# A change to a kernel

A Trainium2 kernel in raw Bass. Each change is traced through the code before it is run; then its result is given, and at the end why.

## The inputs

From the reference program:

~~~python
D_MODEL = 2048
BATCH = 1
SEQ = 512
DEPTH = 1
DEC_BATCH = 1
DEC_SEQ = 64
PAST_LEN = 1024
CHUNK = 64
N_HEADS = D_MODEL // 256
HEAD_DIM = 128
D_ATTN = N_HEADS * HEAD_DIM
D_CONV = D_MODEL // 2
CONV_WIDTH = 31
Q_BLOCK = 128
EPS = 1e-6
D_IN = 4 * D_ATTN + N_HEADS + 3 * D_CONV + 2 * D_MODEL
kernel_name = "fox_conformer_gated_hybrid_stream_step"
_drawn_inputs = setup_inputs
def setup_inputs(seed: int = 0) -> dict:
    key = jax.random.key(seed)
    ks = jax.random.split(key, 24)
    n = jax.random.normal
    D = D_MODEL
    return {
        "x_prompt": n(ks[0], (BATCH, SEQ, D), jnp.float32),
        "x_sample": n(ks[1], (DEC_BATCH, DEC_SEQ, D), jnp.float32),
        "c_prompt": n(ks[2], (BATCH, D), jnp.float32),
        "c_sample": n(ks[3], (DEC_BATCH, D), jnp.float32),
        "cache_k": n(ks[4], (DEPTH, DEC_BATCH, PAST_LEN, N_HEADS, HEAD_DIM), jnp.float32),
        "cache_v": n(ks[5], (DEPTH, DEC_BATCH, PAST_LEN, N_HEADS, HEAD_DIM), jnp.float32),
        "cache_logf": jax.nn.log_sigmoid(3.0 + 0.5 * n(ks[6], (DEPTH, DEC_BATCH, PAST_LEN, N_HEADS), jnp.float32)),
        "state_conv": 0.5 * n(ks[7], (DEPTH, DEC_BATCH, CONV_WIDTH - 1, D_CONV), jnp.float32),
        "w_ada": 0.3 * D ** -0.5 * n(ks[8], (DEPTH, D, 3 * D), jnp.float32),
        "b_ada": 0.02 * n(ks[9], (DEPTH, 3 * D), jnp.float32),
        "norm_g": 1.0 + 0.05 * n(ks[10], (DEPTH, D), jnp.float32),
        "w_in": D ** -0.5 * n(ks[11], (DEPTH, D, D_IN), jnp.float32),
        "b_f": 3.0 + 0.5 * n(ks[12], (DEPTH, N_HEADS), jnp.float32),
        "q_norm_g": 1.0 + 0.05 * n(ks[13], (DEPTH, HEAD_DIM), jnp.float32),
        "k_norm_g": 1.0 + 0.05 * n(ks[14], (DEPTH, HEAD_DIM), jnp.float32),
        "conv_w": CONV_WIDTH ** -0.5 * n(ks[15], (DEPTH, CONV_WIDTH, D_CONV), jnp.float32),
        "conv_b": 0.02 * n(ks[16], (DEPTH, D_CONV), jnp.float32),
        "conv_ln_g": 1.0 + 0.05 * n(ks[17], (DEPTH, D_CONV), jnp.float32),
        "conv_ln_b": 0.02 * n(ks[18], (DEPTH, D_CONV), jnp.float32),
        "w_oa": D_ATTN ** -0.5 * n(ks[19], (DEPTH, D_ATTN, D), jnp.float32),
        "w_ob": D_CONV ** -0.5 * n(ks[20], (DEPTH, D_CONV, D), jnp.float32),
        "w_out": D ** -0.5 * n(ks[21], (DEPTH, D, D), jnp.float32),
    }
def setup_inputs(seed=0):
    import zlib
    import numpy as np
    out = dict(_drawn_inputs(seed))
    spreads = {}
    factors = {'cache_k': 8.0,
     'cache_v': 8.0,
     'cache_logf': 8.0,
     'state_conv': 3.671,
     'q_norm_g': 8.0,
     'conv_b': 8.0,
     'conv_ln_g': 27.187,
     'conv_ln_b': 64.0}
    for name, (base, spread) in spreads.items():
        noise = np.random.default_rng([zlib.crc32(name.encode()), seed]).standard_normal(out[name].shape)
        drawn = base * np.exp(spread * noise) if base else spread * noise
        out[name] = __import__('jax').numpy.asarray(drawn.astype(out[name].dtype))
    for name, factor in factors.items():
        out[name] = (out[name] * factor).astype(out[name].dtype)
    return out
~~~

## The kernel

This version passes the check below. Parts that the changes do not touch are left out, as marked.

~~~python
from contextlib import ExitStack
import concourse.bass as bass
from concourse import mybir
F32 = mybir.dt.float32
F32R = mybir.dt.float32r
ACT = mybir.ActivationFunctionType
ALU = mybir.AluOpType
AX = mybir.AxisListType
P = 128
D = 2048
KT = D // P
NP = 512
NS = 64
T = NP + NS
HC = T // 2
H = 8
PAST = 1024
CT = PAST // P
QB = NP // P
# ... lines 20 to 28 left out
G_PAST = NP
G_NEW = NP + PAST
GW = NP + PAST + NS
UK = 8
UW = UK * P
RING = 4
LEAD = 3
AHEAD = 7
AK = 4
# ... lines 38 to 55 stand in the diff
    with ctx:
        top = [((nc.sbuf_base + 63) // 64) * 64]
        def room(nbytes):
            at = top[0]
            top[0] += (nbytes + 31) // 32 * 32
            return at
        def place(name, shape, at, dt=F32):
            return nc.alloc_sbuf_tensor_at(name, shape, dt, offset=at)
        def sb(name, shape, dt=F32):
            n = 4
            for s in shape[1:]:
                n *= s
            return place(name, shape, room(n), dt)
        TB = T * 4
# ... lines 70 to 72 left out
        ones = sb("ones", [P, P])
        ident = sb("ident", [P, P])
        upto = sb("upto", [P, P])
        after = sb("after", [P, P])
# ... lines 77 to 81 left out
        pick = sb("pick", [4, 2])
        ada_rows = sb("ada_rows", [4, AW])
        b_ada = sb("b_ada", [P, 3 * KT])
        norm_g = sb("norm_g", [P, KT])
        mod = sb("mod", [P, 2 * KT, 2])
        gate = sb("gate", [P, KT, 2])
# ... lines 88 to 96 stand in the diff
        logf = sb("logf", [P, 5, H])
        logf_past = sb("logf_past", [P, CT, H])
# ... lines 99 to 107 left out
        s_at = top[0]
        h_hi = place("h_hi", [P, KT, T], h_hi_at, F32R)
        h_lo = place("h_lo", [P, KT, T], h_lo_at, F32R)
        x_t = place("x_t", [P, KT, T], x_at)
        y_a = place("y_a", [P, H, T], x_at)
        cv = place("cv", [P, H + 1, T], x_at + H * TB)
        yb_hi = place("yb_hi", [P, H, T], h_hi_at, F32R)
        yb_lo = place("yb_lo", [P, H, T], h_hi_at + H * TB, F32R)
        mg_hi = place("mg_hi", [P, KT, T], h_lo_at, F32R)
        mg_lo = place("mg_lo", [P, KT, T], x_at, F32R)
# ... lines 118 to 123 stand in the diff
        vf = sb("vf", [P, T])
        sq = sb("sq", [P, T])
# ... lines 126 to 135 left out
        ext = sb("ext", [P, EXT])
        acc = sb("acc", [P, ACCW])
# ... lines 138 to 143 stand in the diff
        b_at = top[0]
        assert b_at + 4 * TB <= s_m_at
        mu = place("mu", [P, T], b_at)
# ... lines 147 to 157 left out
        ps = ctx.enter_context(nc.psum_tensor("ps", [P, 8, 512], F32))
        g_dram = nc.dram_tensor("g_scratch", [H, GW], F32, kind="Internal").ap()
        gb_dram = nc.dram_tensor("silu_gb_scratch", [H, P, T], F32, kind="Internal").ap()
        m_dram = nc.dram_tensor("sigmoid_m_scratch", [2 * KT, P, T], F32, kind="Internal").ap()
        def sem(name):
            return ctx.enter_context(nc.semaphore(name))
        const_in = sem("const_in")
# ... lines 165 to 167 left out
        zeroed = sem("zeroed")
        w_landed = [sem(f"w_landed{r}") for r in range(RING)]
        hi_ready, lo_ready, w_used = sem("hi_ready"), sem("lo_ready"), sem("w_used")
        tile_evac = sem("tile_evac")
        silu_c = sem("silu_c")
        sqx_ready, sqx_used = sem("sqx_ready"), sem("sqx_used")
# ... lines 174 to 183 stand in the diff
        qkn_ready, k_stored, v_stored = sem("qkn_ready"), sem("k_stored"), sem("v_stored")
        vt_done, vtok_ready = sem("vt_done"), sem("vtok_ready")
# ... lines 186 to 189 left out
        gb_stored, m_stored = sem("gb_stored"), sem("m_stored")
# ... lines 191 to 195 left out
        gb_landed = [sem(f"gb_landed{r}") for r in range(2)]
        yb_ready, ya_hi_ready, ya_lo_ready = sem("yb_ready"), sem("ya_hi_ready"), sem("ya_lo_ready")
        yb_hi_ready, yb_lo_ready = sem("yb_hi_ready"), sem("yb_lo_ready")
        m_landed = [sem(f"m_landed{r}") for r in range(2)]
        gate_ready = sem("gate_ready")
        merged, mg_hi_ready, mg_lo_ready = sem("merged"), sem("mg_hi_ready"), sem("mg_lo_ready")
        c_evac = sem("c_evac")
# ... lines 203 to 206 left out
        def banks(b):
            return ps[:, b:b + 2, 0:HC]
        def halves(ap):
            return ap.rearrange("p (c n) -> p c n", c=2)
        def uses(q):
            return 16 * (q + 1)
        block = ctx.enter_context(nc.Block())
# ... lines 214 to 220 stand in the diff
            for g in range(4):
# ... lines 222 to 227 stand in the diff
            with sp.Fori(0, KT) as g:
# ... lines 229 to 240 stand in the diff
                    load_unit(A0 + A_STEPS * i + u + AHEAD, (u + AHEAD) % RING)
                    if u == 0:
# ... lines 243 to 245 left out
                        sp.dma_start(g_b[:], g_dram[bass.ds(i, 1), :].to_broadcast([P, GW])).then_inc(g_landed, 16)
# ... lines 247 to 263 left out
                    if u == 15:
                        sp.wait_ge(tile_evac, 8 * i + 8)
                        sp.dma_start(gb_dram[i], s_gb[:]).then_inc(gb_stored, 16)
                sp.wait_ge(tile_evac, 8 * i + 9)
                sp.dma_start(m_dram[i], s_m[:]).then_inc(m_stored, 16)
            sp.wait_ge(gb_stored, 16 * H)
            def b_turn(t):
                for u in range(4):
                    sp.wait_ge(lo_ready, B0 + 4 * t + u + AHEAD - RING + 1)
# ... lines 273 to 287 stand in the diff
                for r in range(2):
                    sp.wait_ge(merged, 2 * t)
                    sp.dma_start(m_in[:, r, 0], m_dram[2 * t + r]).then_inc(m_landed[r], 16)
                    sp.dma_start(m_in[:, r, 1], m_dram[2 * t + r + KT]).then_inc(m_landed[r], 16)
                    for u in (2 * r, 2 * r + 1):
                        sp.wait_ge(lo_ready, C0 + 4 * t + u + AHEAD - RING + 1)
# ... lines 294 to 317 left out
        def _(pool):
# ... lines 319 to 331 left out
                               pattern=[[-1, P]], channel_multiplier=1).then_inc(masks_ready, 1)
# ... lines 333 to 338 stand in the diff
                pool.tensor_tensor(ch_sum[:], ch_sum[:], cv[:, i], ALU.add).then_inc(summed, 1)
            pool.wait_ge(centred, 1)
            pool.memset(sq_sum[:], 0.0).then_inc(sq_summed, 1)
            with pool.Fori(0, H) as i:
                pool.wait_ge(sqb_ready, i + 1)
                pool.wait_ge(sq_summed, i + 1)
# ... lines 345 to 351 stand in the diff
            c_hi = c_parts[:, 0:4 * KT].rearrange("p (k r) -> p k r", r=4)[:, :, 0:2]
            act.activation(c_hi, c_silu[:], ACT.Copy).then_inc(silu_c, 1)
            for k in range(KT):
# ... lines 355 to 358 left out
                act.activation(sq_x[:, k % 4], x_t[:, k], ACT.Square).then_inc(sqx_ready, 1)
            def hi(slot, use, prior=None):
                act.wait_ge(w_landed[slot], use)
                if prior is not None:
                    act.wait_ge(w_used, prior)
                act.activation(w_hi[:, slot], w_raw[:, slot], ACT.Copy).then_inc(hi_ready, 1)
            for n in range(LEAD):
                hi(n, uses(0))
# ... lines 367 to 386 stand in the diff
                    return act.activation(dst, banks(2 * (t % 2)), func)
                def norm_root(n, bank):
                    act.wait_ge(ss_done, 2 * i + n + 1)
                    act.wait_ge(qkn_ready, 2 * i + n)
                    act.activation(halves(rs[:]), banks(bank), ACT.Sqrt, scale=1.0 / P, bias=eps_c[:]).then_inc(std_ready, 1)
# ... lines 392 to 399 left out
                for u in range(A_STEPS):
# ... lines 401 to 444 left out
                    if u == 14:
                        act.wait_ge(gb_stored, 16 * i)
                        evac(6, halves(s_gb[:]), ACT.Silu).then_inc(tile_evac, 1)
                    if u == 15:
                        act.wait_ge(tr_done, 5 * i + 5)
# ... lines 450 to 456 stand in the diff
                    for u in (2 * r, 2 * r + 1):
# ... lines 458 to 491 stand in the diff
                    for u in (2 * r, 2 * r + 1):
                        hi((u + LEAD) % RING, uses(C0 // 4 + t + (u + LEAD) // RING), C0 + 4 * t + u)
                    act.wait_ge(merged, 2 * t + r + 1)
                    act.activation(mg_hi[:, 2 * t + r], merge[:], ACT.Copy).then_inc(mg_hi_ready, 1)
            def gate_rows(t):
                act.wait_ge(w_used, D0 + D_STEPS * t + 5)
                act.activation(ada_rows[:], ps[0:4, X, 0:AW], ACT.Copy).then_inc(rows_ready, 1)
# ... lines 499 to 508 left out
        def _(dve):
            base, turn, per, k = [0], [None], [0], [0]
            def step(ins):
                ins.then_inc(chain, 1)
                k[0] += 1
                dve.wait_ge(chain, base[0] + k[0] if turn[0] is None else turn[0] * per[0] + base[0] + k[0])
            def enter(i, n):
                base[0], k[0] = base[0] + k[0], 0
                turn[0], per[0] = i, n
            def leave(turns, first=0):
# ... lines 519 to 524 stand in the diff
            c_part = c_parts[:, 0:4 * KT].rearrange("p (k r) -> p k r", r=4)
            dve.tensor_tensor(c_part[:, :, 2:4], c_silu[:], c_part[:, :, 0:2].bitcast(F32), ALU.subtract).then_inc(parts_ready, 1)
            def lo(ready, slot):
                dve.wait_ge(hi_ready, ready)
                dve.tensor_tensor(w_lo[:, slot], w_raw[:, slot], w_hi[:, slot].bitcast(F32), ALU.subtract).then_inc(lo_ready, 1)
            for n in range(LEAD):
# ... lines 531 to 562 stand in the diff
                    if w == 0:
                        step(dve.tensor_scalar(acc[:], ext[:, 0:ACCW], conv_w[:, 0:1], conv_w[:, W:W + 1], ALU.mult, ALU.add))
                    elif w < W - 1:
                        step(dve.scalar_tensor_tensor(out=acc[:], in0=ext[:, w:w + ACCW], scalar=conv_w[:, w:w + 1],
                                                      in1=acc[:], op0=ALU.mult, op1=ALU.add))
                    else:
                        for a0, n, c0 in ((0, NP, 0), (S_ST, NS, NP)):
                            dve.scalar_tensor_tensor(out=out[:, c0:c0 + n], in0=ext[:, w + a0:w + a0 + n],
                                                     scalar=conv_w[:, w:w + 1], in1=acc[:, a0:a0 + n],
                                                     op0=ALU.mult, op1=ALU.add).then_inc(conv_done, 1)
            CONV = [range(0, 4)] + [range(4 + 3 * j, 7 + 3 * j) for j in range(9)]
            CONV_STEPS = W - 1
# ... lines 575 to 581 stand in the diff
                    dve.wait_ge(std_ready, 2 * i + n + 1)
                    step(dve.reciprocal(rs[:], rs[:]))
                    dve.scalar_tensor_tensor(out=dst[:], in0=dst[:], scalar=qk_g[:, n:n + 1], in1=rs[:],
                                             op0=ALU.mult, op1=ALU.mult).then_inc(qkn_ready, 1)
# ... lines 586 to 642 left out
            def b_los(t, work=lambda r: None):
                for r in range(2):
                    for u in (2 * r, 2 * r + 1):
                        lo(B0 + 4 * t + u + LEAD + 1, (u + LEAD) % RING)
                    work(r)
# ... lines 648 to 655 stand in the diff
            dve.wait_ge(gb_stored, 16 * H)
# ... lines 657 to 683 stand in the diff
            with dve.Fori(0, KT // 2) as t:
                enter(t, 2)
                for r in range(2):
# ... lines 687 to 689 left out
                    bank = 4 * r
# ... lines 691 to 728 left out
                out_tile(KT // 2 - 1, r)
# ... lines 730 to 735 stand in the diff
                    mm = pe.matmul(ps[:, X + c, 0:HC], ones[:], sq_x[:, k % 4, c * HC:(c + 1) * HC], start=(k == 0), stop=(k == KT - 1))
                mm.then_inc(sqx_used, 1)
            def columns(slot, ready, k0, bank, start, stop):
                pe.wait_ge(hi_ready, ready)
                pe.wait_ge(lo_ready, ready)
                for kk in range(AK):
                    cs = c_parts[:, 4 * (k0 + kk):4 * (k0 + kk) + P]
                    for n, w in enumerate((w_hi, w_lo)):
# ... lines 744 to 761 stand in the diff
                for wp, xp in ((whi, xhi), (whi, xlo), (wlo, xhi)):
                    for c in range(2):
                        mm = pe.matmul(out[:, c], wp[:, kk * P:(kk + 1) * P], xp[:, c * HC:(c + 1) * HC],
# ... lines 765 to 767 left out
            def unit(ready, slot, bank, src, k0, start, stop):
                pe.wait_ge(hi_ready, ready)
                pe.wait_ge(lo_ready, ready)
                for kk in range(UK):
# ... lines 772 to 797 stand in the diff
                    pe.wait_ge(sq_ready, 2 * i + n + 1)
                    for c in range(2):
                        mm = pe.matmul(ps[:, bank + c, 0:HC], ones[:], sq[:, c * HC:(c + 1) * HC], start=True, stop=True)
                    mm.then_inc(ss_done, 1)
                def scores(n, bank, q, keys, evacuated):
                    pe.wait_ge(sc_evac, 7 * i + evacuated)
                    pe.matmul(ps[0:q.shape[1], bank, 0:keys.shape[1]], q, keys, start=True, stop=True).then_inc(sc_done, 1)
                def prompt_scores(b):
                    scores(b, X + b % 2, qn[:, P * b:P * (b + 1)], kn[:, 0:P * (b + 1)], max(b - 1, 0))
                def turn_probs(b):
# ... lines 808 to 810 left out
                    for j in range(b + 1):
                        mm = pe.transpose(ps[:, Z, P * j:P * (j + 1)], s_p[:, b % 2, P * j:P * (j + 1)], ident[:])
                    mm.then_inc(tr_done, 1)
                def values(b):
                    pe.wait_ge(pt_ready, 6 * i + b + 1)
                    pe.wait_ge(pv_evac, 5 * i + b)
                    for j in range(b + 1):
                        mm = pe.matmul(ps[:, V, 0:P], v_tok[:, j], p_t[:, j], start=(j == 0), stop=(j == b))
                    mm.then_inc(pv_done, 1)
                for u in range(A_STEPS):
                    t, half = divmod(u, 2)
                    if half == 0:
# ... lines 823 to 828 stand in the diff
                        square_sum(1, Z)
                    if u == 6:
                        pe.wait_ge(tile_evac, 8 * i + 4)
# ... lines 832 to 834 left out
                        pe.transpose(ps[0:NS, V, 0:P], vf[:, NP:T], ident[:]).then_inc(vt_done, 1)
# ... lines 836 to 863 left out
                    if u == 15:
# ... lines 865 to 869 left out
                        pe.matmul(ps[:, V, 0:NS], v_tok[0:NS, QB], pn_t[:], start=False, stop=True).then_inc(pv_done, 1)
            def b_turn(t):
                for u in range(4):
                    if u % 2 == 0:
                        pe.wait_ge(tile_evac, 8 * H + 2 * t + u // 2)
                    unit(B0 + 4 * t + u + 1, u, 2 * (u // 2), h_parts, UK * (u % 2), u % 2 == 0, u % 2 == 1)
            def column_sum(src, done):
# ... lines 877 to 893 stand in the diff
                for r in range(2):
# ... lines 895 to 900 stand in the diff
            merge_turn(0, first=True)
            with pe.Fori(1, KT // 2) as t:
                merge_turn(t)
            def out_turn(t, first=False):
                def part(u, r, half):
                    if half == 0 and not first:
                        pe.wait_ge(y_ready, 6 * t + 3 * r - 3)
                    unit(D0 + D_STEPS * t + u + 1, u % RING, 2 * r, (mg_hi, mg_lo), UK * half, half == 0, half == 1)
                def gate_part(u, k):
# ... lines 910 to 923 stand in the diff
def kernel(**inp):
    import numpy as np
# ... lines 926 to 937 left out
    ada = inp["w_ada"][0].reshape(KT // AK, AK, P, 3 * KT, P)[:, :, :, order + list(range(n_mod, 3 * KT))]
    ada = ada.reshape(KT // AK, AK, P, 3 * KT // 2, AW).transpose(3, 0, 2, 1, 4).reshape(3 * KT // 2, KT // AK, P, UW)
# ... lines 940 to 942 left out
    parts, at = {}, 0
    for name, n in (("q", DA), ("k", DA), ("v", DA), ("f", H), ("ga", DA), ("gl", DA), ("gg", DA), ("gb", DA), ("ma", D), ("mb", D)):
        parts[name] = w_in[:, at:at + n]
# ... lines 946 to 957 stand in the diff
        "c": c.T.reshape(KT, P, 2).transpose(1, 0, 2),
        "b_ada": np.concatenate([b_cols[:, order], b_cols[:, n_mod:]], 1),
# ... lines 960 to 966 stand in the diff
        "k_past": inp["cache_k"][0, 0].transpose(1, 2, 0),
        "v_past": inp["cache_v"][0, 0].reshape(CT, P, H, P).transpose(2, 1, 0, 3).reshape(H, P, PAST),
        "conv_w": np.concatenate([inp["conv_w"][0].T, inp["conv_b"][0][:, None]], 1).reshape(H, P, W + 1),
# ... lines 970 to 986 left out
    return tuple(np.ascontiguousarray(v) for v in (
        y[None, :NP], y[None, NP:],
        kv["k"][None, None, :NP], kv["v"][None, None, :NP],
        got["logf_p"].transpose(1, 0, 2).reshape(1, 1, NP, H), conv["conv_p"],
        kv["k"][None, None, NP:], kv["v"][None, None, NP:],
        got["logf_s"][None, None], conv["conv_s"]))
~~~

## The check

Each version is built for the chip and then run in the instruction-level simulator with its race detector on. The run must end, and the outputs must be finite and agree with the reference within bounds. A version can fail by a data race, a semaphore race, a deadlock, NaN or inf, wrong values, a read of memory that it has not written, or a refusal by the build. The simulator fills memory that was never written with NaN and refuses most reads of bytes that still belong to an earlier tile.

## Change 1, to the kernel above

~~~diff
--- before.py
+++ after.py
@@ -38,18 +38,26 @@
 AW = 2 * P
 A_TILES = 8
 A_STEPS = 2 * A_TILES
-B_TURNS = (2 * KT - H) // 2
+EARLY = 2
+EW = EARLY * P + H
+N_PRE = 4
+M_PRE = EARLY + N_PRE // 2
+B_TURNS = (2 * KT - H - M_PRE) // 2
 N_ADA = RING * KT
 N_A = H * A_STEPS
 N_B = 4 * B_TURNS
 N_C = 2 * KT
 D_STEPS = 8
 N_D = D_STEPS * KT // 2
-A0 = N_ADA
+PRE0 = N_ADA
+A0 = PRE0 + N_PRE
 B0 = A0 + N_A
 C0 = B0 + N_B
 D0 = C0 + N_C
 N_UNITS = D0 + N_D
+CENTRE_TURN = 2
+LN_TURN = CENTRE_TURN + H // 2
+assert B_TURNS == LN_TURN + H // 2
 X, Y, Z, V = 4, 5, 6, 7
 def build(nc, a, o):
     ctx = ExitStack()
@@ -88,9 +96,6 @@
         qk_g = sb("qk_g", [P, 2])
         ln_gb = sb("ln_gb", [P, H, 2])
         ln_cur = sb("ln_cur", [P, 2])
-        w_f = sb("w_f", [P, KT, H])
-        w_f_hi = sb("w_f_hi", [P, KT, H], F32R)
-        w_f_lo = sb("w_f_lo", [P, KT, H], F32R)
         b_f = sb("b_f", [P, 5, H])
         z_f = sb("z_f", [P, 5, H])
         e_f = sb("e_f", [P, 5, H])
@@ -118,6 +123,11 @@
         sq_x = place("sq_x", [P, 4, T], s_at)
         rstd_x = place("rstd_x", [P, T], s_at + 4 * TB)
         g_rows = place("g_rows", [H, GW], s_at + 5 * TB)
+        early_at = s_at + 5 * TB + 4 * GW
+        w_early = place("w_early", [P, KT, EW], early_at)
+        early_hi = place("early_hi", [P, EW + P - H], early_at + 4 * KT * EW, F32R)
+        early_lo = place("early_lo", [P, EW + P - H], early_at + 4 * KT * EW + 4 * (EW + P), F32R)
+        f_rows = place("f_rows", [H, T], early_at + 4 * KT * EW + 8 * (EW + P))
         g_b = sb("g_b", [P, GW])
         qn = sb("qn", [P, T])
         kn = sb("kn", [P, T])
@@ -138,6 +148,7 @@
         s_m_at = top[0]
         s_m = sb("s_m", [P, T])
         end_a = top[0]
+        assert early_at + 4 * KT * EW + 8 * (EW + P) + TB <= s_m_at
         top[0] = s_at
         ya_hi = sb("ya_hi", [P, H, T], F32R)
         ya_lo = sb("ya_lo", [P, H, T], F32R)
@@ -174,10 +185,13 @@
         rstdx_ready, rinv_ready = sem("rstdx_ready"), sem("rinv_ready")
         xn_ready = sem("xn_ready")
         mod_ready = sem("mod_ready")
-        parts_ready, pick_ready = sem("parts_ready"), sem("pick_ready")
+        parts_ready = sem("parts_ready")
         rows_ready, cols_done = sem("rows_ready"), sem("cols_done")
+        pick_ready = sem("pick_ready")
         h_ready, h_hi_ready, h_lo_ready = sem("h_ready"), sem("h_hi_ready"), sem("h_lo_ready")
-        wf_hi_ready, wf_lo_ready = sem("wf_hi_ready"), sem("wf_lo_ready")
+        early_landed, early_hi_ready, early_lo_ready, early_used = (sem(n) for n in ("early_landed", "early_hi_ready", "early_lo_ready", "early_used"))
+        f_rows_ready, f_turned, pre_evac = sem("f_rows_ready"), sem("f_turned"), sem("pre_evac")
+        gp_done = sem("gp_done")
         f_done, f_act, logf_ready, logf_stored = sem("f_done"), sem("f_act"), sem("logf_ready"), sem("logf_stored")
         g_done, g_rows_ready, g_stored, g_landed = sem("g_done"), sem("g_rows_ready"), sem("g_stored"), sem("g_landed")
         sq_ready, ss_done, std_ready = sem("sq_ready"), sem("ss_done"), sem("std_ready")
@@ -214,7 +228,7 @@
         @block.sync
         def _(sp):
             for dst, src in ((c_in, a["c"]), (b_ada, a["b_ada"]), (norm_g, a["norm_g"]), (qk_g, a["qk_g"]),
-                             (ln_gb, a["ln_gb"]), (w_f, a["w_f"]), (b_f, a["b_f"]), (logf_past, a["logf_past"])):
+                             (ln_gb, a["ln_gb"]), (b_f, a["b_f"]), (logf_past, a["logf_past"])):
                 sp.dma_start(dst[:], src).then_inc(const_in, 16)
             def load_unit(n, slot):
                 sp.dma_start(w_raw[:, slot], a["w"][n]).then_inc(w_landed[slot], 16)
@@ -222,6 +236,7 @@
                 sp.dma_start(x_t[:, 4 * g:4 * g + 4], a["x"][:, 4 * g:4 * g + 4]).then_inc(x_landed[g], 16)
             for n in range(RING):
                 load_unit(n, n)
+            sp.dma_start(w_early[:], a["w_early"]).then_inc(early_landed, 16)
             for n in range(RING, AHEAD):
                 sp.wait_ge(lo_ready, n - RING + 1)
                 load_unit(n, n % RING)
@@ -229,12 +244,22 @@
                 for u in range(4):
                     sp.wait_ge(lo_ready, 4 * g + u + AHEAD - RING + 1)
                     load_unit(4 * g + u + AHEAD, (u + AHEAD) % RING)
-            sp.wait_ge(logf_ready, 1)
-            sp.dma_start(o["logf_p"], logf[:, 0:QB]).then_inc(logf_stored, 16)
-            sp.dma_start(o["logf_s"], logf[NS:P, QB]).then_inc(logf_stored, 16)
+            def store_pre(k):
+                sp.wait_ge(pre_evac, k + 1)
+                sp.dma_start(m_dram[H + k], s_m[:]).then_inc(m_stored, 16)
+            for u in range(N_PRE):
+                sp.wait_ge(lo_ready, PRE0 + u + AHEAD - RING + 1)
+                load_unit(PRE0 + u + AHEAD, (u + AHEAD) % RING)
+                if u == 1:
+                    sp.wait_ge(logf_ready, 1)
+                    sp.dma_start(o["logf_p"], logf[:, 0:QB]).then_inc(logf_stored, 16)
+                    sp.dma_start(o["logf_s"], logf[NS:P, QB]).then_inc(logf_stored, 16)
+                if u >= 1:
+                    store_pre(u - 1)
             sp.wait_ge(g_rows_ready, 4)
             sp.dma_start(g_dram, g_rows[:]).then_inc(g_stored, 16)
             sp.wait_ge(g_stored, 16)
+            store_pre(M_PRE - 1)
             with sp.Fori(0, H) as i:
                 for u in range(A_STEPS):
                     sp.wait_ge(lo_ready, A0 + A_STEPS * i + u + AHEAD - RING + 1)
@@ -273,15 +298,14 @@
                     load_unit(B0 + 4 * t + u + AHEAD, (u + AHEAD) % RING)
                     if u % 2:
                         sp.wait_ge(tile_evac, 8 * H + 2 * t + u // 2 + 2)
-                        sp.dma_start(m_dram[2 * t + H + u // 2], s_m[:]).then_inc(m_stored, 16)
-            with sp.Fori(0, 7) as t:
+                        sp.dma_start(m_dram[2 * t + H + M_PRE + u // 2], s_m[:]).then_inc(m_stored, 16)
+            with sp.Fori(0, LN_TURN) as t:
                 b_turn(t)
-            with sp.Fori(0, 4) as t:
+            with sp.Fori(0, H // 2) as t:
                 for r in range(2):
                     sp.wait_ge(yb_ready, 2 * t)
                     sp.dma_start(gb_in[:, r], gb_dram[2 * t + r]).then_inc(gb_landed[r], 16)
-                b_turn(t + 7)
-            b_turn(11)
+                b_turn(t + LN_TURN)
             sp.wait_ge(m_stored, 16 * 2 * KT)
             sp.wait_ge(yb_lo_ready, H)
             with sp.Fori(0, KT // 2) as t:
@@ -333,6 +357,8 @@
             pool.wait_ge(rinv_ready, 1)
             with pool.Fori(0, KT) as i:
                 pool.tensor_tensor(x_t[:, i], x_t[:, i], rstd_x[:], ALU.mult).then_inc(xn_ready, 1)
+                pool.wait_ge(early_hi_ready, i + 1)
+                pool.tensor_tensor(early_lo[:, 0:EW], w_early[:, i], early_hi[:, 0:EW].bitcast(F32), ALU.subtract).then_inc(early_lo_ready, 1)
             with pool.Fori(0, H + 1) as i:
                 pool.wait_ge(conv_done, 2 * (i + 1))
                 pool.wait_ge(summed, i)
@@ -345,7 +371,7 @@
                 pool.tensor_tensor(sq_sum[:], sq_sum[:], sq_b[:], ALU.add).then_inc(sq_summed, 1)
         @block.scalar
         def _(act):
-            act.wait_ge(const_in, 16 * 8)
+            act.wait_ge(const_in, 16 * 7)
             act.activation(c_silu[:], c_in[:], ACT.Silu).then_inc(silu_c, 1)
             act.wait_ge(zeroed, 1)
             act.wait_ge(silu_c, 1)
@@ -367,20 +393,50 @@
             act.wait_ge(sqx_used, KT)
             act.wait_ge(masks_ready, 1)
             act.activation(halves(rstd_x[:]), banks(X), ACT.Sqrt, scale=1.0 / D, bias=eps_c[:]).then_inc(rstdx_ready, 1)
-            with act.Fori(0, KT) as g:
+            act.wait_ge(early_landed, 16)
+            act.wait_ge(zeroed, 3)
+            def ada_group(g, first=False, second=False):
                 for u in range(4):
-                    hi((u + LEAD) % RING, uses(g + (u + LEAD) // RING), 4 * g + u)
+                    hi((u + LEAD) % RING, uses(g + (u + LEAD) // RING), 4 * g + u if not (first and u == 0) else None)
+                    if u == 1 and not first:
+                        h_part(g - 1, first=second)
                 act.wait_ge(w_used, 4 * g + 4)
                 act.activation(ada_rows[:], ps[0:4, 0, 0:AW], ACT.Copy).then_inc(rows_ready, 1)
-                act.wait_ge(h_ready, 2 * g + 2)
-                act.activation(h_hi[:, g], x_t[:, g], ACT.Copy).then_inc(h_hi_ready, 1)
-            act.activation(w_f_hi[:], w_f[:], ACT.Copy).then_inc(wf_hi_ready, 1)
+            def h_part(k, first=False):
+                if not first:
+                    act.wait_ge(early_used, k)
+                act.activation(early_hi[:, 0:EW], w_early[:, k], ACT.Copy).then_inc(early_hi_ready, 1)
+                act.wait_ge(h_ready, 2 * k + 2)
+                act.activation(h_hi[:, k], x_t[:, k], ACT.Copy).then_inc(h_hi_ready, 1)
+            ada_group(0, first=True)
+            ada_group(1, second=True)
+            with act.Fori(2, KT) as g:
+                ada_group(g)
+            h_part(KT - 1)
+            def pre_hi(u):
+                hi((u + LEAD) % RING, uses((PRE0 + u + LEAD) // RING), PRE0 + u)
+            def pre_out(k, bank):
+                if k:
+                    act.wait_ge(m_stored, 16 * k)
+                act.activation(halves(s_m[:]), banks(bank), ACT.Sigmoid).then_inc(pre_evac, 1)
+            act.wait_ge(f_done, 1)
+            act.activation(halves(f_rows[:]), ps[0:H, 2:4, 0:HC], ACT.Copy).then_inc(f_rows_ready, 1)
+            pre_hi(0)
             act.wait_ge(tile_evac, 1)
             act.activation(e_f[:], z_f[:], ACT.Abs).then_inc(f_act, 1)
             act.wait_ge(f_act, 1)
             act.activation(e_f[:], e_f[:], ACT.Exp, scale=-1.0).then_inc(f_act, 1)
             act.wait_ge(f_act, 2)
             act.activation(e_f[:], e_f[:], ACT.Ln, bias=ones[:, 0:1]).then_inc(f_act, 1)
+            pre_hi(1)
+            act.wait_ge(early_used, KT)
+            pre_out(0, 4)
+            pre_hi(2)
+            pre_out(1, 6)
+            pre_out(2, 2)
+            pre_hi(3)
+            act.wait_ge(w_used, PRE0 + N_PRE)
+            pre_out(3, 4)
             act.wait_ge(g_stored, 16)
             with act.Fori(0, H) as i:
                 def evac(t, dst, func):
@@ -450,7 +506,7 @@
                         act.activation(ps_t[:].rearrange("p j q -> p (j q)"), ps[:, Z, :], ACT.Copy).then_inc(pt_ready, 1)
                         act.activation(pn_t[:], ps[0:NS, X, 0:NS], ACT.Copy).then_inc(pt_ready, 1)
                 act.wait_ge(w_used, A0 + A_STEPS * i + 16)
-                act.wait_ge(m_stored, 16 * i)
+                act.wait_ge(m_stored, 16 * (M_PRE + i))
                 evac(7, halves(s_m[:]), ACT.Sigmoid).then_inc(tile_evac, 1)
             def b_turn(t, work=lambda r: None):
                 for r in range(2):
@@ -458,34 +514,33 @@
                         hi((u + LEAD) % RING, uses(B0 // 4 + t + (u + LEAD) // RING), B0 + 4 * t + u)
                     work(r)
                     act.wait_ge(w_used, B0 + 4 * t + 2 * r + 2)
-                    act.wait_ge(m_stored, 16 * (H + 2 * t + r))
+                    act.wait_ge(m_stored, 16 * (H + M_PRE + 2 * t + r))
                     act.activation(halves(s_m[:]), banks(2 * r), ACT.Sigmoid).then_inc(tile_evac, 1)
-            with act.Fori(0, 2) as t:
+            with act.Fori(0, CENTRE_TURN) as t:
                 b_turn(t)
             act.wait_ge(pv_evac, 5 * H)
             act.wait_ge(k_stored, 16 * H)
             act.wait_ge(v_stored, 16 * H)
             act.wait_ge(gb_stored, 16 * H)
             act.wait_ge(conv_done, 2 * (H + 1))
-            with act.Fori(2, 6) as t:
+            with act.Fori(CENTRE_TURN, LN_TURN) as t:
                 def squares(r):
-                    c = 2 * (t - 2) + r
+                    c = 2 * (t - CENTRE_TURN) + r
                     act.activation(ya_hi[:, c], y_a[:, c], ACT.Copy).then_inc(ya_hi_ready, 1)
                     act.wait_ge(centred, c + 2)
                     act.wait_ge(sq_summed, c + 1)
                     act.activation(sq_b[:], cv[:, c + 1], ACT.Square).then_inc(sqb_ready, 1)
                 b_turn(t, squares)
-            b_turn(6)
             act.wait_ge(var_done, 1)
             act.activation(halves(rstd[:]), banks(X), ACT.Sqrt, scale=1.0 / (H * P), bias=eps_c[:]).then_inc(rstd_ready, 1)
-            with act.Fori(7, 11) as t:
+            with act.Fori(LN_TURN, B_TURNS) as t:
                 def silus(r):
-                    c = 2 * (t - 7) + r
+                    c = 2 * (t - LN_TURN) + r
                     act.wait_ge(scaled, c + 1)
                     act.activation(cv[:, c + 1], cv[:, c + 1], ACT.Silu, scale=ln_cur[:, 0:1], bias=ln_cur[:, 1:2]).then_inc(ln_silu, 1)
                 b_turn(t, silus)
-            b_turn(11)
             with act.Fori(0, H) as c:
+                act.wait_ge(yb_ready, c + 1)
                 act.activation(yb_hi[:, c], cv[:, c + 1], ACT.Copy).then_inc(yb_hi_ready, 1)
             with act.Fori(0, KT // 2) as t:
                 for r in range(2):
@@ -519,6 +574,8 @@
                 assert k[0] == per[0], (k[0], per[0])
                 base[0], k[0], turn[0] = base[0] + turns * per[0], 0, None
             dve.memset(c_parts[:].bitcast(F32), 0.0).then_inc(zeroed, 1)
+            dve.memset(early_hi[:].bitcast(F32), 0.0).then_inc(zeroed, 1)
+            dve.memset(early_lo[:].bitcast(F32), 0.0).then_inc(zeroed, 1)
             dve.wait_ge(masks_ready, 1)
             dve.tensor_tensor(pick[:], ident[0:4, 0:2], ident[0:4, 2:4], ALU.add).then_inc(pick_ready, 1)
             dve.wait_ge(silu_c, 2)
@@ -531,32 +588,50 @@
                 lo(n + 1, n)
             dve.wait_ge(rstdx_ready, 1)
             dve.reciprocal(rstd_x[:], rstd_x[:]).then_inc(rinv_ready, 1)
-            with dve.Fori(0, KT) as g:
-                enter(g, 1)
+            dve.wait_ge(gp_done, 1)
+            for bank, at in ((6, G_PAST), (7, G_PAST + 512)):
+                dve.tensor_copy(g_rows[:, at:at + 512], ps[0:H, bank, :]).then_inc(g_rows_ready, 1)
+            def h_tile(k):
+                m = 2 * k
+                dve.wait_ge(cols_done, k + 1)
+                dve.tensor_scalar(mod[:, m], ps[:, 1, 0:2], b_ada[:, bass.ds(m, 1)], None, ALU.add).then_inc(mod_ready, 1)
+                step(dve.tensor_scalar(mod[:, m + 1], ps[:, 1, 2:4], b_ada[:, bass.ds(m + 1, 1)], 1.0, ALU.add, ALU.add))
+                dve.tensor_scalar(mod[:, m + 1], mod[:, m + 1], norm_g[:, bass.ds(k, 1)], None, ALU.mult).then_inc(mod_ready, 1)
+                dve.wait_ge(mod_ready, m + 2)
+                dve.wait_ge(xn_ready, k + 1)
+                for lo_, hi_, s in ((0, NP, 0), (NP, T, 1)):
+                    dve.tensor_scalar(x_t[:, k, lo_:hi_], x_t[:, k, lo_:hi_], mod[:, m + 1, s:s + 1],
+                                      mod[:, m, s:s + 1], ALU.mult, ALU.add).then_inc(h_ready, 1)
+            def h_low(k):
+                dve.wait_ge(h_hi_ready, k + 1)
+                dve.tensor_tensor(h_lo[:, k], x_t[:, k], h_hi[:, k].bitcast(F32), ALU.subtract).then_inc(h_lo_ready, 1)
+            def ada_los(g, work=False):
                 for u in range(4):
                     lo(4 * g + u + LEAD + 1, (u + LEAD) % RING)
-                m = 2 * g
-                dve.wait_ge(cols_done, g + 1)
-                dve.tensor_scalar(mod[:, m], ps[:, Z, 0:2], b_ada[:, bass.ds(m, 1)], None, ALU.add).then_inc(mod_ready, 1)
-                step(dve.tensor_scalar(mod[:, m + 1], ps[:, Z, 2:4], b_ada[:, bass.ds(m + 1, 1)], 1.0, ALU.add, ALU.add))
-                dve.tensor_scalar(mod[:, m + 1], mod[:, m + 1], norm_g[:, bass.ds(g, 1)], None, ALU.mult).then_inc(mod_ready, 1)
-                dve.wait_ge(mod_ready, m + 2)
-                dve.wait_ge(xn_ready, g + 1)
-                for lo_, hi_, s in ((0, NP, 0), (NP, T, 1)):
-                    dve.tensor_scalar(x_t[:, g, lo_:hi_], x_t[:, g, lo_:hi_], mod[:, m + 1, s:s + 1],
-                                      mod[:, m, s:s + 1], ALU.mult, ALU.add).then_inc(h_ready, 1)
-                dve.wait_ge(h_hi_ready, g + 1)
-                dve.tensor_tensor(h_lo[:, g], x_t[:, g], h_hi[:, g].bitcast(F32), ALU.subtract).then_inc(h_lo_ready, 1)
-                leave(KT)
-            dve.wait_ge(wf_hi_ready, 1)
-            dve.tensor_tensor(w_f_lo[:], w_f[:], w_f_hi[:].bitcast(F32), ALU.subtract).then_inc(wf_lo_ready, 1)
-            dve.wait_ge(f_done, 1)
-            dve.tensor_tensor(z_f[:], ps[:, 0, 0:5 * H].rearrange("p (t h) -> p t h", h=H), b_f[:], ALU.add).then_inc(tile_evac, 1)
+                    if work and u == 1:
+                        h_tile(g - 1)
+                if work:
+                    h_low(g - 1)
+            ada_los(0)
+            with dve.Fori(1, KT) as g:
+                enter(g - 1, 1)
+                ada_los(g, True)
+                leave(KT - 1)
+            h_tile(KT - 1)
+            h_low(KT - 1)
+            def pre_lo(u):
+                lo(PRE0 + u + LEAD + 1, (u + LEAD) % RING)
+            pre_lo(0)
+            dve.wait_ge(f_turned, 1)
+            dve.tensor_tensor(z_f[:], ps[:, 1, 0:5 * H].rearrange("p (t h) -> p t h", h=H), b_f[:], ALU.add).then_inc(tile_evac, 1)
             dve.wait_ge(f_act, 3)
             dve.scalar_tensor_tensor(out=logf[:], in0=z_f[:], scalar=0.0, in1=e_f[:], op0=ALU.min, op1=ALU.subtract).then_inc(logf_ready, 1)
+            pre_lo(1)
             dve.wait_ge(g_done, 1)
-            for bank, at, n, sign in ((X, 0, NP, -1.0), (Y, G_PAST, 512, 1.0), (Z, G_PAST + 512, 512, 1.0), (V, G_NEW, NS, -1.0)):
-                dve.tensor_scalar(g_rows[:, at:at + n], ps[0:H, bank, 0:n], sign, None, ALU.mult).then_inc(g_rows_ready, 1)
+            for bank, at, n in ((0, 0, NP), (1, G_NEW, NS)):
+                dve.tensor_scalar(g_rows[:, at:at + n], ps[0:H, bank, 0:n], -1.0, None, ALU.mult).then_inc(g_rows_ready, 1)
+            pre_lo(2)
+            pre_lo(3)
             dve.wait_ge(g_stored, 16)
             def conv_step(taps, out):
                 for w in taps:
@@ -575,7 +650,7 @@
             dve.memset(ext[:], 0.0).then_inc(zeroed, 1)
             dve.memset(conv_w[:], 0.0).then_inc(zeroed, 1)
             dve.memset(s_s[NS:P, 0:P], 0.0).then_inc(zeroed, 1)
-            dve.wait_ge(zeroed, 4)
+            dve.wait_ge(zeroed, 6)
             with dve.Fori(0, H) as i:
                 enter(i, CONV_STEPS + 2 + 2 * 5)
                 def normed(n, dst):
@@ -648,8 +723,8 @@
             dve.wait_ge(u_ready, 2 * H)
             dve.wait_ge(cw_landed, 32 * H)
             conv_of = [range(0, 8), range(8, 16), range(16, 24), range(24, 31)]
-            b_los(0, lambda r: conv_step(conv_of[r], cv[:, H]))
-            b_los(1, lambda r: conv_step(conv_of[2 + r], cv[:, H]))
+            for t in range(CENTRE_TURN):
+                b_los(t, lambda r: conv_step(conv_of[2 * t + r], cv[:, H]))
             dve.wait_ge(mean_done, 1)
             dve.wait_ge(k_stored, 16 * H)
             dve.wait_ge(v_stored, 16 * H)
@@ -657,27 +732,25 @@
             dve.wait_ge(c_stored, 32 * H)
             dve.tensor_scalar(halves(mu[:]), banks(X), 1.0 / (H * P), None, ALU.mult).then_inc(centred, 1)
             dve.wait_ge(centred, 1)
-            with dve.Fori(2, 6) as t:
+            with dve.Fori(CENTRE_TURN, LN_TURN) as t:
                 def centre(r):
-                    c = 2 * (t - 2) + r
+                    c = 2 * (t - CENTRE_TURN) + r
                     dve.tensor_tensor(cv[:, c + 1], cv[:, c + 1], mu[:], ALU.subtract).then_inc(centred, 1)
                     dve.wait_ge(ya_hi_ready, c + 1)
                     dve.tensor_tensor(ya_lo[:, c], y_a[:, c], ya_hi[:, c].bitcast(F32), ALU.subtract).then_inc(ya_lo_ready, 1)
                 b_los(t, centre)
-            b_los(6)
             dve.wait_ge(rstd_ready, 1)
             step(dve.reciprocal(rstd[:], rstd[:]))
-            with dve.Fori(7, 11) as t:
+            with dve.Fori(LN_TURN, B_TURNS) as t:
                 def scale_c(r):
-                    c = 2 * (t - 7) + r
+                    c = 2 * (t - LN_TURN) + r
                     dve.tensor_copy(ln_cur[:], ln_gb[:, c]).then_inc(lncur_ready, 1)
                     dve.wait_ge(lncur_ready, c + 1)
                     dve.tensor_tensor(cv[:, c + 1], cv[:, c + 1], rstd[:], ALU.mult).then_inc(scaled, 1)
                     dve.wait_ge(ln_silu, c + 1)
-                    dve.wait_ge(gb_landed[r], 16 * (t - 6))
+                    dve.wait_ge(gb_landed[r], 16 * (t - LN_TURN + 1))
                     dve.tensor_tensor(cv[:, c + 1], cv[:, c + 1], gb_in[:, r], ALU.mult).then_inc(yb_ready, 1)
                 b_los(t, scale_c)
-            b_los(11)
             with dve.Fori(0, H) as c:
                 dve.wait_ge(yb_hi_ready, c + 1)
                 dve.tensor_tensor(yb_lo[:, c], cv[:, c + 1], yb_hi[:, c].bitcast(F32), ALU.subtract).then_inc(yb_lo_ready, 1)
@@ -730,6 +803,12 @@
         @block.tensor
         def _(pe):
             pe.wait_ge(masks_ready, 4)
+            pe.wait_ge(const_in, 16 * 7)
+            for tt in range(CT):
+                for t2 in range(tt, CT):
+                    mm = pe.matmul(ps[0:H, 6 + tt // 4, P * (tt % 4):P * (tt % 4 + 1)], logf_past[:, t2], ones[:] if t2 > tt else after[:],
+                                   start=(t2 == tt), stop=(t2 == CT - 1))
+            mm.then_inc(gp_done, 1)
             for k in range(KT):
                 pe.wait_ge(sqx_ready, k + 1)
                 for c in range(2):
@@ -744,18 +823,11 @@
                         mm = pe.matmul(ps[:, bank, 0:AW], cs, w[:, slot, AW * kk:AW * (kk + 1)],
                                        start=(start and kk == 0 and n == 0), stop=(stop and kk == AK - 1 and n == 1))
                 mm.then_inc(w_used, 1)
-            def to_columns(group):
+            def to_columns(group, bank):
                 pe.wait_ge(rows_ready, group + 1)
                 for m in range(2):
-                    mm = pe.matmul(ps[:, Z, 2 * m:2 * m + 2], ada_rows[:, P * m:P * (m + 1)], pick[:], start=True, stop=True)
+                    mm = pe.matmul(ps[:, bank, 2 * m:2 * m + 2], ada_rows[:, P * m:P * (m + 1)], pick[:], start=True, stop=True)
                 mm.then_inc(cols_done, 1)
-            pe.wait_ge(parts_ready, 1)
-            pe.wait_ge(pick_ready, 1)
-            with pe.Fori(0, KT) as g:
-                for u in range(4):
-                    columns(u, 4 * g + u + 1, AK * u, 0, u == 0, u == 3)
-                pe.wait_ge(mod_ready, 2 * g)
-                to_columns(g)
             def three(out, w, kk, parts, start, stop):
                 (whi, wlo), (xhi, xlo) = w, parts
                 n = 0
@@ -772,26 +844,54 @@
                     mm = three(banks(bank), (w_hi[:, slot], w_lo[:, slot]), kk, (src[0][:, k0 + kk], src[1][:, k0 + kk]),
                                start and kk == 0, stop and kk == UK - 1)
                 mm.then_inc(w_used, 1)
-            pe.wait_ge(h_lo_ready, KT)
-            pe.wait_ge(wf_lo_ready, 1)
-            pe.wait_ge(mod_ready, 2 * KT)
+            def early_products(k, first=False, last=False):
+                pe.wait_ge(h_lo_ready, k + 1)
+                pe.wait_ge(early_lo_ready, k + 1)
+                for n, at in enumerate((EARLY * P, 0, P)):
+                    for m, (wp, xp) in enumerate(((early_hi, h_hi), (early_hi, h_lo), (early_lo, h_hi))):
+                        for c in range(2):
+                            mm = pe.matmul(ps[:, 2 + 2 * n + c, 0:HC], wp[:, at:at + P], xp[:, k, c * HC:(c + 1) * HC],
+                                           start=(first and m == 0), stop=(last and m == 2))
+                    if last and n == 0:
+                        mm.then_inc(f_done, 1)
+                mm.then_inc(early_used, 1)
+            pe.wait_ge(parts_ready, 1)
+            pe.wait_ge(pick_ready, 1)
+            pe.wait_ge(g_rows_ready, 2)
+            def ada_group(g, turned=True, k=None, first=False):
+                if turned:
+                    pe.wait_ge(rows_ready, g)
+                for u in range(4):
+                    columns(u, 4 * g + u + 1, AK * u, 0, u == 0, u == 3)
+                    if u == 1 and turned:
+                        to_columns(g - 1, 1)
+                if k is not None:
+                    early_products(k, first)
+            ada_group(0, turned=False)
+            ada_group(1)
+            ada_group(2, k=0, first=True)
+            with pe.Fori(3, KT) as g:
+                ada_group(g, k=g - 2)
+            to_columns(KT - 1, 1)
+            early_products(KT - 2)
+            early_products(KT - 1, last=True)
+            pe.wait_ge(f_rows_ready, 1)
             for tt in range(5):
                 at = P * tt if tt < QB else T - P
-                for k in range(KT):
-                    for n, (x_, w_) in enumerate(((h_hi, w_f_hi), (h_lo, w_f_hi), (h_hi, w_f_lo))):
-                        mm = pe.matmul(ps[:, 0, H * tt:H * (tt + 1)], x_[:, k, at:at + P], w_[:, k],
-                                       start=(k == 0 and n == 0), stop=(k == KT - 1 and n == 2))
-            mm.then_inc(f_done, 1)
+                mm = pe.transpose(ps[:, 1, H * tt:H * (tt + 1)], f_rows[:, at:at + P], ident[0:H, 0:H])
+            mm.then_inc(f_turned, 1)
+            unit(PRE0 + 1, 0, 2, (h_hi, h_lo), 0, True, False)
             pe.wait_ge(logf_ready, 1)
             for tt in range(QB):
                 for t2 in range(tt + 1):
-                    pe.matmul(ps[0:H, X, P * tt:P * (tt + 1)], logf[:, t2], ones[:] if t2 < tt else upto[:], start=(t2 == 0), stop=(t2 == tt))
-            for tt in range(CT):
-                for t2 in range(tt, CT):
-                    pe.matmul(ps[0:H, Y + tt // 4, P * (tt % 4):P * (tt % 4 + 1)], logf_past[:, t2], ones[:] if t2 > tt else after[:],
-                              start=(t2 == tt), stop=(t2 == CT - 1))
-            pe.matmul(ps[0:H, V, 0:NS], logf[NS:P, QB], upto[NS:P, NS:P], start=True, stop=True).then_inc(g_done, 1)
+                    pe.matmul(ps[0:H, 0, P * tt:P * (tt + 1)], logf[:, t2], ones[:] if t2 < tt else upto[:], start=(t2 == 0), stop=(t2 == tt))
+            pe.matmul(ps[0:H, 1, 0:NS], logf[NS:P, QB], upto[NS:P, NS:P], start=True, stop=True).then_inc(g_done, 1)
+            unit(PRE0 + 2, 1, 2, (h_hi, h_lo), UK, False, True)
+            pe.wait_ge(pre_evac, 1)
+            unit(PRE0 + 3, 2, 4, (h_hi, h_lo), 0, True, False)
+            unit(PRE0 + 4, 3, 4, (h_hi, h_lo), UK, False, True)
             pe.wait_ge(g_rows_ready, 4)
+            pe.wait_ge(pre_evac, 3)
             h_parts = (h_hi, h_lo)
             with pe.Fori(0, H) as i:
                 def square_sum(n, bank):
@@ -823,6 +923,7 @@
                         pe.wait_ge(tile_evac, 8 * i + t)
                     unit(A0 + A_STEPS * i + u + 1, u % RING, 2 * (t % 2), h_parts, UK * half, half == 0, half == 1)
                     if u == 2:
+                        pe.wait_ge(pre_evac, M_PRE)
                         pe.wait_ge(pv_evac, 5 * i)
                         square_sum(0, X)
                     if u == 4:
@@ -877,17 +978,17 @@
                 for c in range(2):
                     mm = pe.matmul(ps[:, X + c, 0:HC], ones[:], src[:, c * HC:(c + 1) * HC], start=True, stop=True)
                 mm.then_inc(done, 1)
-            with pe.Fori(0, 2) as t:
+            with pe.Fori(0, CENTRE_TURN) as t:
                 b_turn(t)
             pe.wait_ge(summed, H + 1)
             column_sum(ch_sum, mean_done)
-            with pe.Fori(2, 7) as t:
+            with pe.Fori(CENTRE_TURN, LN_TURN) as t:
                 b_turn(t)
             pe.wait_ge(sq_summed, H + 1)
             column_sum(sq_sum, var_done)
-            with pe.Fori(7, B_TURNS) as t:
+            with pe.Fori(LN_TURN, B_TURNS) as t:
                 b_turn(t)
-            pe.wait_ge(tile_evac, 8 * H + 2 * B_TURNS + 1)
+            pe.wait_ge(tile_evac, 8 * H + 2 * B_TURNS)
             pe.wait_ge(ya_lo_ready, H)
             pe.wait_ge(rstd_ready, 1)
             def merge_turn(t, first=False):
@@ -895,6 +996,8 @@
                     if not first:
                         pe.wait_ge(merged, 2 * t + r - 1)
                     unit(C0 + 4 * t + 2 * r + 1, 2 * r, 4 * r, (ya_hi, ya_lo), 0, True, True)
+                    if first and r == 0:
+                        pe.wait_ge(tile_evac, 8 * H + 2 * B_TURNS + 1)
                     if first:
                         pe.wait_ge(yb_lo_ready, H)
                     unit(C0 + 4 * t + 2 * r + 2, 2 * r + 1, 4 * r + 2, (yb_hi, yb_lo), 0, True, True)
@@ -910,14 +1013,18 @@
                     columns(u % RING, D0 + D_STEPS * t + u + 1, AK * k, X, k == 0, k == 3)
                 gate_part(0, 0)
                 gate_part(1, 1)
+                if first:
+                    pe.wait_ge(mg_lo_ready, UK)
                 part(2, 0, 0)
                 gate_part(3, 2)
                 gate_part(4, 3)
+                if first:
+                    pe.wait_ge(mg_lo_ready, KT)
                 part(5, 0, 1)
-                to_columns(KT + t)
+                to_columns(KT + t, Z)
                 part(6, 1, 0)
                 part(7, 1, 1)
-            pe.wait_ge(mg_lo_ready, KT)
+            pe.wait_ge(c_evac, KT)
             out_turn(0, first=True)
             with pe.Fori(1, KT // 2) as t:
                 out_turn(t)
@@ -946,12 +1053,14 @@
         at += n
     u = {n: units(p).reshape(-1, 2, P, UW) for n, p in parts.items() if n != "f"}
     turns = np.stack([u[n][:H] for n in ("q", "k", "v", "ga", "gl", "gg", "gb", "ma")], 1).reshape(-1, P, UW)
-    rest = np.concatenate([u["ma"][H:], u["mb"]], 0).reshape(-1, P, UW)
+    rest = np.concatenate([u["ma"][H:], u["mb"]], 0)
+    pre, rest = rest[EARLY:M_PRE].reshape(-1, P, UW), rest[M_PRE:].reshape(-1, P, UW)
+    early = np.concatenate([parts["ma"][:, H * P:(H + EARLY) * P], parts["f"]], 1)
     w_o = np.stack([units(inp["w_oa"][0]), units(inp["w_ob"][0])], 1).reshape(-1, P, UW)
     w_out = units(inp["w_out"][0]).reshape(KT // 2, 4, P, UW)
     gate = ada[KT:]
     last = np.stack([gate[:, 0], gate[:, 1], w_out[:, 0], gate[:, 2], gate[:, 3], w_out[:, 1], w_out[:, 2], w_out[:, 3]], 1)
-    stream = np.concatenate([ada[:KT].reshape(-1, P, UW), turns, rest, w_o, last.reshape(-1, P, UW)], 0)
+    stream = np.concatenate([ada[:KT].reshape(-1, P, UW), pre, turns, rest, w_o, last.reshape(-1, P, UW)], 0)
     arrays = {
         "x": xt.transpose(1, 0, 2),
         "xt": xt,
@@ -960,7 +1069,7 @@
         "norm_g": cols(inp["norm_g"][0]),
         "qk_g": np.stack([inp["q_norm_g"][0], inp["k_norm_g"][0]], 1),
         "ln_gb": np.stack([cols(inp["conv_ln_g"][0]), cols(inp["conv_ln_b"][0])], 2),
-        "w_f": parts["f"].reshape(KT, P, H).transpose(1, 0, 2),
+        "w_early": early.reshape(KT, P, EW).transpose(1, 0, 2),
         "b_f": np.broadcast_to(inp["b_f"][0], (P, 5, H)),
         "logf_past": inp["cache_logf"][0, 0].reshape(CT, P, H).transpose(1, 0, 2),
         "w": stream,
~~~

### Trace

1. Hunks in order.
- Constants: `EARLY=2`, `EW=264`, `N_PRE=4`, `M_PRE=4`, `B_TURNS=10`, PRE0=64, A0=68, B0=196, C0=236, D0=268.
- SBUF: `w_f*` removed; `w_early`, `early_hi`, `early_lo`, `f_rows` laid over the A-phase area.
- Semaphores: `early_*`, `f_rows_ready`, `f_turned`, `pre_evac`, `gp_done` added.
- SP: `const_in` has seven loads; `store_pre`; B loop shortened.
- Pool: `early_lo` inside the xn loop.
- ACT: `h_part` delayed by one group; `pre_hi`, `pre_out`; shifted m_stored counts; a `yb_ready` wait.
- DVE: two memsets, past g rows early, `h_tile`/`h_low` one group late, `pre_lo`.
- PE: past sums first in banks 6, 7; columns in bank 1; early products in banks 2 to 7; f transposes in bank 1; merge and out waits moved.
- Host: `pre`, `early`, stream order.

2. Does the overlay fit? `early_at` is s_at+11520+6400. `w_early` takes 16896, the two parts 2·1568, `f_rows` 2304; the end is s_at+40256. The older assert `b_at + 4 * TB <= s_m_at` already needs 36864+9216 = 46080 bytes before s_m, so the new assert holds. The slice `wp[:, 256:384]` ends exactly at the width 384. Columns 264 to 383 are zeroed, and ACT waits `zeroed` 3 before its first early_hi write.

3. Who reuses those bytes? ACT, DVE and SP wait `g_stored` 16 before phase A. That follows `g_rows_ready` 4, then `g_done`, which PE issues after the f transposes and all early products; those waited on Pool's early_lo. Every early reader precedes every A writer. The count `zeroed` 6 is c_parts, two early memsets, ext, conv_w, s_s.

4. Do ACT and PE deadlock in the delayed groups? In ACT group g, after u=1, `h_part(g-1)` waits `early_used` g-1, meaning product g-2, which PE runs at the end of its group g. PE needs hi and lo 4g+4; ACT and DVE have by then produced 3+4g+2 = 4g+5. At g=15 that is 64 against 65. Product g-2 also needs `h_lo_ready` g-1, from DVE's group g-1, and `early_lo_ready` g-1, which follows ACT's `h_part(g-2)`. `h_tile(g-1)` needs `cols_done` g, which PE gives after column u=1. No cycle forms. After the loop, `h_part(15)` waits for product 14, issued after `to_columns(15)`.

5. The wait `pe.wait_ge(mod_ready, 2 * g)` is gone. Can bank 1 be overwritten while DVE reads it? PE's `to_columns(g-1)` waits `rows_ready` g. ACT gives that after `h_part(g-2)` in group g-1, which waits `h_ready` 2(g-2)+2. DVE's h_tile(g-2) increments that only after its own `mod_ready` wait, so bank 1 has been read. For g=16, rows_ready 16 follows h_ready 30, tile 14. For g=2, h_part(0) gives the same. The row buffer `ada_rows` is rewritten after w_used 4g+4, behind to_columns(g-1) in PE order; the Trainium skill says matmuls start and complete in program order.

6. early_hi rewriting: ACT waits `early_used` k before tile k. PE had waited `early_lo_ready` k, so Pool's read of the old early_hi is over. Pool rewrites early_lo behind `early_hi_ready` i+1, hence behind PE's use. Pool's x_t loop now lags ACT: h_tile(k) needs `xn_ready` k+1, which needs early_hi k from h_part(k-1), one group earlier. This is satisfied.

7. PSUM accumulation: six banks, 2 to 7, hold one group each across k, with `start` only at k=0, m=0. Columns use bank 0, to_columns bank 1. As the skill's PSUM page has it, a first matmul clears bits only in its own bank, so the open sums survive. Banks 6, 7 were read by DVE before `g_rows_ready` 2; banks 4, 5 by ACT's Sqrt before `rstdx_ready`, an ancestor of h_lo.

8. f path: `f_done` after n=0 of the last tile; ACT copies banks 2, 3 rows 0..7, f columns following 256 ma columns in `early`. PE waits `f_rows_ready`, transposes [8,128] with ident[0:8,0:8] into bank 1 (mod long read), then writes bank 2. Logf sums enter bank 1 only after `logf_ready`, past DVE's z_f read. Token offsets 0,128,256,384,448 are unchanged.

9. Pre phase. pre_out(0) bank 4 gives ma 8; pre_out(1) bank 6 gives ma 9; pre_out(2) bank 2 follows `pre_hi(2)`, whose prior is w_used 66, exactly units 65 and 66. pre_out(3) waits 68. PE rewrites bank 4 after pre_evac 1, bank 2 after 3, bank 4 again at u=2 after 4. SP: store 0 follows lo_ready 69, store 1 lo_ready 70, store 2 lo_ready 71. lo 70 needs hi 70, issued before pre_out(1); lo 71 needs hi 71, from pre_hi(3), issued before pre_out(3), which is what waits for store 2. store 3 comes after g_stored, and nothing before that needs it. Stores never overlap, since each pre_out waits 16·k.

10. Counts. m_stored: 4+8+20 = 32. Tiles: H+0..3, then `2 * t + H + M_PRE`, last 18+12+1 = 31. Slot use: unit 67 is use 16 of slot 3. All bases divide by four. DVE's chain: enter(g-1,1), leave(15), one step more outside.

11. B phase. CENTRE 2..5, LN 6..9. ACT waits `var_done` after turn 5; PE's sum follows its own turn 5 and needs only squares already issued. The gb_in load now starts after turn 5's evacuation, which follows `centred` 9, so even mu is dead. gb_in's place is left out. yb_hi lies over h_hi: ACT's last b_turn waits w_used B0+40, so h reads are finished.

12. Merge: bank 0 needs tile_evac 8H+20, bank 2 one more; both waits stand before their units. Out: `c_evac` KT replaces mg_lo_ready for bank reuse. Its increments are left out; `enter(t, 2)` with two r fits one c_evac per tile but does not prove it. mg reads are guarded: UK before part(2,0,0), KT before part(5,0,1). DVE and ACT finish these without needing PE's later units.

13. New operands: Pool's subtraction has SBUF operands only. `c_parts` had the same bitcast memset, and early_lo otherwise mirrors DVE's w_lo form. The Trainium skill does not say that Pool may not produce float32r. The seven const loads match both printed waits of 16·7.

14. Weighing: the riskiest new access is bank 1 without the mod_ready wait, closed by `act.wait_ge(h_ready, 2 * k + 2)` ahead of rows_ready. The unprinted c_evac count remains the main uncertainty. No printed line leads to a failure, so the version is expected to pass.

Verdict before the run: it passes the check (chance of passing: 81 in 100).

### Result

The version passed the check.

## Why change 1 passed

A near version failed with a data race:

~~~text
RaceCondition: Single-core race (core 0)
READ(cv_85) without proper synchronization with prior op WRITE(cv_85) which is DVE instruction #1024, but this READ is only synchronized with DVE instructions through #1023.
Prior Instruction I-2414 : DVE TensorTensor wait:S[gb_landed1]>=R[DVE_tmp_2383] out=[dt.float32@cv_85_set:R[DVE_tmp_2410][[5184, 128], [1, 576]]] in=[dt.float32@cv_85_set:R[DVE_tmp_2410][[5184, 128], [1, 576]], dt.float32@gb_in_121_set+576:[[1152, 128], [1, 576]]] op=AluOpType.mult  update:S[yb_ready]++1
[cut]
~~~

From that version to this one:

~~~diff
--- before.py
+++ after.py
@@ -541,4 +541,5 @@
                 b_turn(t, silus)
             with act.Fori(0, H) as c:
+                act.wait_ge(yb_ready, c + 1)
                 act.activation(yb_hi[:, c], cv[:, c + 1], ACT.Copy).then_inc(yb_hi_ready, 1)
             with act.Fori(0, KT // 2) as t:
~~~

The easiest place to break is ACT's final copy `yb_hi[:, c], cv[:, c + 1]`, which reads tiles that DVE has just multiplied by `gb_in`.

In the passing kernel an extra turn protected it. ACT's `b_turn(11)` ended on `w_used` B0+48. PE needs `lo_ready` B0+48 for that unit, and DVE makes it at u=0 of `b_los(11)`, after the last `yb_ready` multiply.

Change 1 drops that turn. The last turn is now t=9, and ACT ends on `w_used` B0+40. DVE makes lo B0+40 at u=0 of the same turn, before either multiply. `act.wait_ge(scaled, c + 1)` at c=7 reaches only the `rstd` multiply ahead of the final one.

`act.wait_ge(yb_ready, c + 1)` closes the gap. The near version lacks only that line. Its message names the unordered write: instruction I-2414, a multiply waiting on `gb_landed1`, DVE #1024, while ACT's view stops at #1023. The write is therefore an r=1 multiply; likely the pair is c=7, and #1023 likely the `scaled` multiply. The deciding rule, from the message, is that a read on another engine needs synchronization that reaches the write itself.

The trace in hindsight. The forecast was right. The deciding place was hardly traced: step 1 lists "a `yb_ready` wait", and step 11 follows `yb_hi` only as an overwrite of `h_hi`. It never asks what orders ACT's read of `cv` after the removed turn. Step 14 picks bank 1 as the riskiest access; step 5's argument for it holds on recount.

The recounts agree: the overlay end of s_at+40256, lo_ready 69 to 71, 32 stores, last tile 31, `tile_evac` 8H+20. Step 12's reading of `c_evac` rested on left-out increments. The pass settles that wait for the simulator, along with step 13's Pool float32r doubt; a chip was not run.

To carry over. When a trailing loop turn is removed, list the cross-engine reads after it and check that some remaining wait reaches the last producer write; here the removed turn's `w_used` wait had ordered ACT's read of `cv` only by way of DVE's later `lo_ready`.
